# A change to a kernel

A Trainium2 kernel in raw Bass for eight cores. Each change is traced through the code before it is run; then its result is given, and at the end why.

## The inputs

From the reference program:

~~~python
D_MODEL = 1024
BATCH = 32
SEQ = 2048
DEPTH = 1
DEC_BATCH = 32
DEC_SEQ = 64
PAST_LEN = 4096
CHUNK = 64
N_HEADS = 8
HEAD_DIM = 64
ATT_DIM = N_HEADS * HEAD_DIM
BAND_CHUNKS = 8
BAND_PAST = BAND_CHUNKS * CHUNK
MAX_REL = 128
CONV_DIM = 512
CONV_W = 3
D_FF = -(-8 * D_MODEL // (3 * 256)) * 256
IN_DIM = 3 * CONV_DIM + 3 * ATT_DIM + 2 * D_MODEL
RMS_EPS = 1e-6
NEG_INF = -1e30
def setup_inputs(seed: int = 0) -> dict:
    key = jax.random.key(seed)
    ks = jax.random.split(key, 20)
    kv_rows = min(BAND_PAST, PAST_LEN)
    n = jax.random.normal
    f32 = jnp.float32
    return {
        "x_prompt": n(ks[0], (BATCH, SEQ, D_MODEL), f32),
        "x_sample": n(ks[1], (DEC_BATCH, DEC_SEQ, D_MODEL), f32),
        "state_conv": n(ks[2], (DEPTH, DEC_BATCH, CONV_W - 1, CONV_DIM), f32),
        "cache_k": n(ks[3], (DEPTH, DEC_BATCH, kv_rows, N_HEADS, HEAD_DIM), f32),
        "cache_v": n(ks[4], (DEPTH, DEC_BATCH, kv_rows, N_HEADS, HEAD_DIM), f32),
        "g_mix": 1.0 + 0.1 * n(ks[5], (DEPTH, D_MODEL), f32),
        "w_in": n(ks[6], (DEPTH, D_MODEL, IN_DIM), f32) * D_MODEL ** -0.5,
        "w_conv": n(ks[7], (DEPTH, CONV_W, CONV_DIM), f32) * CONV_W ** -0.5,
        "w_conv_out": n(ks[8], (DEPTH, CONV_DIM, D_MODEL), f32) * CONV_DIM ** -0.5,
        "rel_bias": 0.5 * n(ks[9], (DEPTH, N_HEADS, 2 * MAX_REL + 1), f32),
        "w_attn_out": n(ks[10], (DEPTH, ATT_DIM, D_MODEL), f32) * ATT_DIM ** -0.5,
        "w_out": n(ks[11], (DEPTH, D_MODEL, D_MODEL), f32) * D_MODEL ** -0.5,
        "g_ffn": 1.0 + 0.1 * n(ks[12], (DEPTH, D_MODEL), f32),
        "w_ff1": n(ks[13], (DEPTH, D_MODEL, D_FF), f32) * D_MODEL ** -0.5,
        "w_ff3": n(ks[14], (DEPTH, D_MODEL, D_FF), f32) * D_MODEL ** -0.5,
        "w_ff2": n(ks[15], (DEPTH, D_FF, D_MODEL), f32) * D_FF ** -0.5,
        "g_final": 1.0 + 0.1 * n(ks[16], (D_MODEL,), f32),
    }
~~~

## The kernel

This version passes the check below. Parts that the changes do not touch are left out, as marked.

~~~python
import numpy as np
from contextlib import ExitStack
import concourse.bass as bass
import concourse.mybir as mybir
from concourse.bass_utils import run_bass_kernel_spmd
F32 = mybir.dt.float32
BF16 = mybir.dt.bfloat16
AF = mybir.ActivationFunctionType
ALU = mybir.AluOpType
NCORES = 8
D = 1024
DFF = 2816
NH = 8
CD = 512
AD = 512
IN_DIM = 5120
SEQ = 2048
PB = 4
# ... lines 19 to 25 stand in the diff
MASKV = -30000.0
NT = PB * 4 + 1
LAST = NT - 1
KG = [(0, 8), (8, 8), (16, 6)]
class Tile2:
    def __init__(self, h, width):
        self.h = h
# ... lines 33 to 57 stand in the diff
def stores_kv(t):
    return t == LAST or t % 4 == 3
def rows(t):
    return 128 if t < LAST else 64
def cols(t):
    return 512 if t < LAST else 256
def attention_units(t):
    out = []
    for sub in range(4):
        if is_prompt(t):
            ti = t % 4
            blocks = []
            for j in range(5):
                kbg = ti * 4 + sub - 4 + j
                if kbg >= 0:
                    blocks.append((j, ti % 2 if kbg // 4 == ti else (ti - 1) % 2, kbg % 4, 128))
        else:
            blocks = [(j, sub % 2, j, 128) for j in range(4)] + [(4, 2, sub, 64)]
        for h in range(NH):
            out.append((sub, h, blocks))
    return out
def plan_groups():
    order, bank, before = {}, {}, {}
    holder = [None] * 8
    at = [0]
# ... lines 83 to 85 left out
        before[key] = holder[b]
        holder[b] = key
    def turn(key, nb=8):
        b = at[0] % nb
        at[0] = (b + 1) % nb
        book(key, b)
    for sub in range(4):
        turn(("t1", 0, sub))
    for t in range(NT):
# ... lines 95 to 98 left out
        if stores_kv(t):
            for sub in range(4):
                turn(("ks", t, sub))
        for sub in range(4):
            turn(("v", t, sub))
        for c in range(4):
            for j in range(3):
                turn(("conv", t, c, j))
        for m in range(16):
            turn(("g", t, m))
        for i in range(34):
            if t == LAST and i in (10, 18):
                for kb in range(4):
                    turn(("ck", 2 + (i == 18), kb), 2)
# ... lines 113 to 119 left out
        if t + 1 == LAST:
            for s in range(2):
                for kb in range(4):
                    turn(("ck", s, kb))
        for m in range(8):
            turn(("co", t, m))
            turn(("ao", t, m))
        for sub in range(4):
            for hf in range(2):
                turn(("wo", t, sub, hf))
# ... lines 130 to 132 left out
        for i in range(11):
            for jj in range(4):
                turn(("f", t, i, jj))
        if t + 1 < NT:
            for sub in range(4):
                turn(("t1", t + 1, sub))
        for hf in range(2):
            for sub in range(4):
                book(("f2", t, hf, sub), hf * 4 + sub)
    return order, bank, before
def plan_scratch():
    slot, before, nth = {}, {}, {}
    holder = [None] * NSCR
    count = {}
    def book(key):
        s = len(slot) % NSCR
        slot[key] = s
        before[key] = holder[s]
        holder[s] = key
        kind = (key[0] if key[0] not in ("ks", "vs") else "kv", s)
        count[kind] = count.get(kind, 0) + 1
        nth[key] = count[kind]
    def caches(s):
        for kb in range(4):
            book(("ck", s, kb))
            book(("cv", s, kb))
    for t in range(NT):
        if stores_kv(t):
            for sub in range(4):
                book(("ks", t, sub))
            for sub in range(4):
                book(("vs", t, sub))
# ... lines 165 to 178 left out
    return slot, before, nth
def build_program():
    nc = bass.Bass("TRN2", target_bir_lowering=False)
    def din(name, shape):
        return nc.dram_tensor(name, shape, F32, kind="ExternalInput")
    def dout(name, shape):
# ... lines 185 to 226 stand in the diff
            return Tile2(es.enter_context(nc.sbuf_tensor(name, shape, dtp)), width)
        xbuf = [sbt(f"xbuf{i}", [128, 4, 1024], F32) for i in range(2)]
        xn = [sbt(f"xn{i}", [128, 1024], BF16) for i in range(4)]
        junk = sbt("junk", [128, 1024], BF16)
        xnT = sbt("xnT", [128, 8, 512], BF16)
        qT = sbt("qT", [128, 4, 512], BF16)
        kT = [sbt(f"kT{i}", [128, 4, 512], BF16) for i in range(3)]
        va = [sbt(f"va{i}", [128, 4, 768], BF16) for i in range(3)]
        ubuf = [sbt(f"u{i}", [128, 528], F32) for i in range(4)]
# ... lines 236 to 240 left out
        biasT = sbt("biasT", [128, 8, 2, 128], F32)
        cbias = sbt("cbias", [128, 8], F32)
# ... lines 243 to 247 left out
        wring = [sbt(f"wring{i}", [128, 4096], BF16) for i in range(NS)]
        gfin = sbt("gfin", [128, 1024], F32)
        ident = sbt("ident", [128, 128], BF16)
        gmixc = sbt("gmixc", [128, 8], F32)
        gffnc = sbt("gffnc", [128, 8], F32)
        wcT = sbt("wcT", [128, 3, 4], F32)
        epsc = sbt("epsc", [128, 1], F32)
        stats = [[sbt(f"st{n}_{s}", [128, 4], F32) for s in range(4)] for n in range(3)]
        identf = sbt("identf", [128, 128], F32)
        psf, psb = [], []
        for i in range(8):
            h = es.enter_context(nc.psum_tensor(f"ps{i}", [128, 512], F32))
            psf.append(Tile2(h, 512))
            psb.append(Tile2(h.bitcast(BF16), 1024))
        def sem(name):
            return es.enter_context(nc.semaphore(name))
# ... lines 264 to 270 stand in the diff
        cc_done, u_done, tap_done, z_done = sem("cc_done"), sem("u_done"), sem("tap_done"), sem("z_done")
        prefix_done = sem("prefix_done")
        gate_done = sem("gate_done")
        sS_done, plow_done, p_done, rsum_done, o_done = sem("sS_done"), sem("plow_done"), sem("p_done"), sem("rsum_done"), sem("o_done")
# ... lines 275 to 287 stand in the diff
        cs_sem = sem("convstore")
        pk_sem = [sem("ksthrough"), sem("vsthrough")]
        y_sem = [sem(f"ystore{i}") for i in range(8)]
        def norm_no(kind, t, sub):
            if kind == 0:
                return sub + 1 if t == 0 else 4 + 12 * (t - 1) + 4 + sub + 1
            if kind == 1:
                return 4 + 12 * t + sub + 1
            return 4 + 12 * t + (8 if t + 1 < NT else 4) + sub + 1
        def xn_no(kind, t, sub):
            return 8 * t + 4 * kind + sub + 1
        def kv_no(t, sub):
            return 4 * ([x for x in range(NT) if stores_kv(x)].index(t)) + sub + 1
        def wait_evicted(e, key):
# ... lines 302 to 312 left out
            elif kind == "ks":
# ... lines 314 to 319 left out
            elif kind == "conv":
# ... lines 321 to 329 left out
            elif kind == "ck":
                e.wait_ge(ckT_done, 4 * t + key[2] + 1)
            elif kind == "co":
                e.wait_ge(ma_done, 8 * t + key[2] + 1)
            elif kind == "ao":
                e.wait_ge(mb_done, 8 * t + key[2] + 1)
            elif kind == "wo":
# ... lines 337 to 343 left out
        for t in range(NT):
            for i, (sub, h, blocks) in enumerate(attention_units(t)):
                if blocks[0][0] < 3:
                    low_no[t, i] = len(low_no) + 1
        def wait_scratch(e, key):
# ... lines 349 to 352 left out
            if kind in ("ks", "vs"):
# ... lines 354 to 358 left out
            elif kind == "ck":
                e.wait_ge(group_done, order[old])
            elif kind == "cv":
                e.wait_ge(cva_done, 4 * t + old[2] + 1)
            elif kind in ("ma", "mb"):
                e.wait_ge(merged_done, 8 * t + old[2] + 1)
            elif kind == "silu":
                e.wait_ge(h_done, 22 * t + old[2] + 1)
        def w_slot(t, name):
            return (t * NU + unit_no[name]) % NS
# ... lines 369 to 376 stand in the diff
            if name == "k":
                return ("ks", t, 3) if stores_kv(t) else ("k", t, 3)
            if name == "v":
                return ("v", t, 3)
            if name[:4] == "conv":
                return ("conv", t, int(name[4]), 2)
            if name[0] == "g":
                return ("g", t, 4 * int(name[1]) + 3)
            if name in ("co", "ao"):
                return (name, t, 7)
            if name[:2] == "wo":
                return ("wo", t, 3, int(name[2]))
            if name[:2] == "ff":
# ... lines 390 to 392 left out
        for t in range(NT):
            for hf in range(2):
                for kg in range(3):
                    f2_no[t, hf, kg] = len(f2_no) + 1
        f2_done = sem("f2_done")
        def wait_unit_used(e, n):
            end = unit_ends(n // NU, units[n % NU][0])
            if end[0] == "f2part":
                if end[3] == 2:
                    e.wait_ge(group_done, order["f2", end[1], end[2], 3])
                else:
                    e.wait_ge(f2_done, 2 * (2 * end[1] + end[2]) + end[3] + 1)
            else:
                e.wait_ge(group_done, order[end])
        def cur_buf(t):
            return (t % 4) % 2 if is_prompt(t) else 2
# ... lines 409 to 441 stand in the diff
                for c in range(4):
                    load_weights(e, issued)
                    issued += 1
# ... lines 445 to 456 stand in the diff
                if t + 1 < NT:
                    load_x(e, t + 1)
                if t == LAST:
                    load_cache(e, 2)
                    load_cache(e, 3)
                if t + 1 == LAST:
                    load_cache(e, 0)
                    load_cache(e, 1)
                for i in range(21):
                    load_weights(e, issued)
# ... lines 467 to 491 stand in the diff
            for kb in range(4):
                for kind, src, sems in (("ck", ck, ck_sem), ("cv", cv, cv_sem)):
                    key = (kind, s, kb)
                    i = slot[key]
                    wait_scratch(e, key)
                    e.dma_start(out=scr[i].ap(0, [[1, 512]]),
                                in_=bass.AP(src, (s * KVR + kb * 128) * AD, [[AD, 128], [1, AD]])).then_inc(sems[i], 16)
        def pool_program(e):
            e.memset(scr[0].ap(0, [[1, 128]]), 0.0).then_inc(init_done, 1)
            e.wait_ge(init_done, 1)
            e.affine_select(out=scr[0].ap(0, [[1, 128]]), in_=scr[0].ap(0, [[1, 128]]), pattern=[[-1, 128]],
                            compare_op=ALU.not_equal, fill=1.0, base=0, channel_multiplier=1).then_inc(init_done, 1)
            e.memset(epsc.ap(0, [[1, 1]]), EPS).then_inc(init_done, 1)
            for i in range(3):
# ... lines 506 to 517 stand in the diff
                    for sub in range(4):
                        e.wait_ge(ks_done, kv_no(t, sub))
                        store_kv(e, t, sub, ("ks", t, sub), kp, ks)
                    for sub in range(4):
                        e.wait_ge(vs_done, kv_no(t, sub))
                        store_kv(e, t, sub, ("vs", t, sub), vp, vs)
                if is_prompt(t) and t % 4 == 3:
                    for c in range(4):
# ... lines 526 to 542 stand in the diff
                    if t >= 2:
                        e.wait_ge(y_sem[4 * p + sub], 16 * ((t - 2) // 2 + 1))
                    if is_prompt(t):
                        dst = bass.AP(yp, ((t // 4) * SEQ + (t % 4) * 512 + sub * 128) * D, [[D, 128], [1, D]])
                    else:
                        dst = bass.AP(ys, sub * SL * D, [[D, 64], [1, D]])
                    e.dma_start(out=dst, in_=xbuf[p].ap(sub * 1024, [[1, 1024]], pn=rows(t))).then_inc(y_sem[4 * p + sub], 16)
# ... lines 550 to 552 left out
            for i in range(NSCR):
                n = max([slot_nth[k] for k in slot if k[0] in ("ks", "vs") and slot[k] == i])
                e.wait_ge(kv_sem[i], 16 * n)
            e.wait_ge(cs_sem, 16 * stored)
            for i in range(2):
                e.wait_ge(pk_sem[i], 16)
            e.memset(epsc.ap(0, [[1, 1]]), EPS)
        def store_kv(e, t, sub, key, dst_p, dst_s):
# ... lines 561 to 563 left out
            if is_prompt(t):
                d_ap = bass.AP(dst_p, ((t // 4) * KVR + sub * 128) * AD, [[AD, 128], [1, AD]])
            else:
                d_ap = bass.AP(dst_s, (sub * KVR + (KVR - SL)) * AD, [[AD, 64], [1, AD]])
            e.dma_start(out=d_ap, in_=scr[i].ap(0, [[1, 512]], pn=rows(t))).then_inc(kv_sem[i], 16)
        def pe_transposes(e, kind, t, sub):
            key = (("t1", "t2")[kind], t, sub)
            b, n = bank[key], rows(t)
# ... lines 572 to 577 left out
        def pe_feature_group(e, key, t, name, c0, rhs, nk):
            b = bank[key]
            wait_evicted(e, bank_before[key])
            for kc in range(nk):
                ins = e.matmul(psf[b].ap(0, [[1, cols(t)]]), lhsT=w_ap(t, name, kc, c0, 128),
                               rhs=rhs.ap(kc * 512, [[1, cols(t)]]), start=(kc == 0), stop=(kc == nk - 1))
            ins.then_inc(group_done, 1)
        def pe_token_group(e, key, t, name, sub, lhs):
            b, n = bank[key], rows(t)
# ... lines 587 to 591 left out
        def pe_scores(e, t, i):
            sub, h, blocks = attention_units(t)[i]
            nq = rows(t)
            hp, hc = h % 2, h // 2
            for kind, part in (("sa", [x for x in blocks if x[0] < 3]), ("sb", [x for x in blocks if x[0] >= 3])):
# ... lines 597 to 601 left out
                for (j, buf, kb, nk) in part:
                    kcol = kb * 128 if nk == 128 else kb * 64
                    ins = e.matmul(psf[b].ap((j if j < 3 else j - 3) * 128, [[1, nq]], pn=nk),
                                   lhsT=kT[buf].ap(hc * 512 + kcol, [[1, nk]], p0=hp * 64, pn=64),
                                   rhs=qT.ap(hc * 512 + sub * nq, [[1, nq]], p0=hp * 64, pn=64), start=True, stop=True)
                ins.then_inc(group_done, 1)
        def pe_values(e, t, i):
            sub, h, blocks = attention_units(t)[i]
            nq = rows(t)
# ... lines 611 to 616 left out
            for (j, buf, kb, nk) in blocks:
                if j == 0 and nq == 128:
                    parts.append((j, buf, kb, 0, 128, 0, 64))
                    parts.append((j, buf, kb, 64, 64, 64, 64))
                else:
                    parts.append((j, buf, kb, 0, nk, 0, nq))
            for x, (j, buf, kb, k0, kn, q0, qn) in enumerate(parts):
                ins = e.matmul(psf[b].ap(q0, [[1, qn]]),
                               lhsT=va[buf].ap(kb * 768 + hc * 192 + hp * 64, [[1, 128]], p0=k0, pn=kn),
                               rhs=pT[i % 2].ap(j * 128 + q0, [[1, qn]], p0=k0, pn=kn),
                               start=(x == 0), stop=(x == len(parts) - 1), skip_group_check=True)
            ins.then_inc(group_done, 1)
        def pe_cache(e, s):
            for kb in range(4):
                key = ("ck", s, kb)
# ... lines 632 to 638 left out
        def tensor_program(e):
# ... lines 640 to 643 left out
            for t in range(NT):
# ... lines 645 to 651 left out
                if stores_kv(t):
                    for sub in range(4):
                        pe_token_group(e, ("ks", t, sub), t, "k", sub, xnT)
# ... lines 655 to 657 left out
                for c in range(4):
                    wait_weights(e, t, f"conv{c}")
                    for j in range(3):
                        pe_feature_group(e, ("conv", t, c, j), t, f"conv{c}", 128 * j, xnT, 8)
# ... lines 662 to 689 left out
                wait_weights(e, t, "co")
                wait_weights(e, t, "ao")
                e.wait_ge(z_done, 4 * t + 4)
                for m in range(8):
                    pe_feature_group(e, ("co", t, m), t, "co", m * 128, zT, 4)
                    if m == 0:
                        e.wait_ge(o_done, 32 * t + 32)
                    pe_feature_group(e, ("ao", t, m), t, "ao", m * 128, oT, 4)
# ... lines 698 to 700 left out
                for sub in range(4):
                    for hf in range(2):
                        pe_token_group(e, ("wo", t, sub, hf), t, f"wo{hf}", sub, merged)
# ... lines 704 to 707 left out
                for i in range(11):
                    wait_weights(e, t, f"ff{i}")
                    for jj in range(4):
                        pe_feature_group(e, ("f", t, i, jj), t, f"ff{i}", jj * 128, xnT, 8)
                if t + 1 < NT:
# ... lines 713 to 715 left out
                n = rows(t)
                for hf in range(2):
                    for kg, (k0, nk) in enumerate(KG):
                        wait_weights(e, t, f"w2_{hf}_{kg}")
                        for sub in range(4):
                            key = ("f2", t, hf, sub)
                            if kg == 0:
                                wait_evicted(e, bank_before[key])
                            for kc in range(nk):
                                ins = e.matmul(psf[bank[key]].ap(0, [[1, 512]], pn=n),
                                               lhsT=arena_bf.ap((k0 + kc) * 512 + sub * n, [[1, n]]),
                                               rhs=w_ap(t, f"w2_{hf}_{kg}", kc, 0, 512),
                                               start=(kg == 0 and kc == 0), stop=(kg == 2 and kc == nk - 1))
                            if kg == 2:
                                ins.then_inc(group_done, 1)
                        if kg < 2:
                            ins.then_inc(f2_done, 1)
        def act_stats(e, kind, t, sub):
            n, p = rows(t), t % 2
            st = stats[kind][sub]
            x = xbuf[p].ap(sub * 1024, [[1, 1024]], pn=n)
# ... lines 737 to 740 left out
            e.activation(out=st.ap(1, [[1, 1]], pn=n), in_=st.ap(0, [[1, 1]], pn=n), func=AF.Ln, scale=1.0 / D,
                         bias=epsc.ap(0, [[1, 1]], pn=n)).then_inc(ln_done, 1)
# ... lines 743 to 745 left out
        def act_norm(e, kind, t, sub):
            n, p = rows(t), t % 2
# ... lines 748 to 753 left out
            e.activation(out=xn[sub].ap(0, [[1, 1024]], pn=n), in_=xbuf[p].ap(sub * 1024, [[1, 1024]], pn=n), func=AF.Copy,
                         scale=stats[kind][sub].ap(2, [[1, 1]], pn=n)).then_inc(xn_done, 1)
        def act_softmax(e, t, i):
            sub, h, blocks = attention_units(t)[i]
            nq, pb = rows(t), i % 2
# ... lines 759 to 764 left out
            if low:
                e.wait_ge(group_done, order["sa", t, i])
                e.activation(out=pT[pb].ap(low[0] * 128, [[128, len(low)], [1, nq]]),
                             in_=psf[bank["sa", t, i]].ap(low[0] * 128, [[128, len(low)], [1, nq]]), func=AF.Exp,
                             bias=cbias.ap(h, [[1, 1]])).then_inc(plow_done, 1)
            e.wait_ge(sS_done, 32 * t + i + 1)
            parts = [(high[0][0], len(high), 128)] if all(x[3] == 128 for x in high) else [(x[0], 1, x[3]) for x in high]
            for (j0, nj, nk) in parts:
                ins = e.activation(out=pT[pb].ap(j0 * 128, [[128, nj], [1, nq]], pn=nk),
# ... lines 774 to 789 stand in the diff
                                 func=AF.Copy, scale=0.125).then_inc(q_done, 1)
                if stores_kv(t):
                    for sub in range(4):
                        key = ("ks", t, sub)
                        wait_scratch(e, key)
                        e.wait_ge(group_done, order[key])
                        e.activation(out=scr[slot[key]].ap(0, [[1, 512]], pn=rows(t)),
                                     in_=psf[bank[key]].ap(0, [[1, 512]], pn=rows(t)), func=AF.Copy).then_inc(ks_done, 1)
                for c in range(4):
                    key = ("cc", t, c)
                    wait_scratch(e, key)
                    e.wait_ge(group_done, order["conv", t, c, 0])
                    e.activation(out=scr[slot[key]].ap(0, [[1, cols(t)]]),
                                 in_=psf[bank["conv", t, c, 0]].ap(0, [[1, cols(t)]]), func=AF.Copy).then_inc(cc_done, 1)
# ... lines 804 to 807 left out
                    e.activation(out=arena.ap(m * 512, [[1, cols(t)]]), in_=psf[bank["g", t, m]].ap(0, [[1, cols(t)]]),
                                 func=AF.Sigmoid).then_inc(gate_done, 1)
                for i in range(32):
                    act_softmax(e, t, i)
                for sub in range(4):
                    e.wait_ge(x1_done, 8 * t + 2 * sub + 2)
# ... lines 814 to 821 stand in the diff
                        wait_scratch(e, key)
                        e.wait_ge(group_done, order["f", t, i, cc])
                        e.activation(out=scr[slot[key]].ap(0, [[1, cols(t)]]),
                                     in_=psf[bank["f", t, i, cc]].ap(0, [[1, cols(t)]]), func=AF.Silu).then_inc(silu_done, 1)
                for sub in range(4):
                    e.wait_ge(x2_done, 8 * t + 4 + sub + 1)
                    act_stats(e, 2, t, sub)
        def dve_xnT(e, kind, t, sub):
            key = (("t1", "t2")[kind], t, sub)
            n = rows(t)
            g = gffnc if kind else gmixc
# ... lines 833 to 835 left out
        def dve_bias(e, t, i):
            sub, h, blocks = attention_units(t)[i]
            nq, pb = rows(t), i % 2
# ... lines 839 to 843 left out
            for (j0, nj, nk) in parts:
                jj = j0 - 3
                ins = e.tensor_tensor(out=sS[pb].ap(jj * 128, [[128, nj], [1, nq]], pn=nk),
                                      in0=psf[bank["sb", t, i]].ap(jj * 128, [[128, nj], [1, nq]], pn=nk),
                                      in1=biasT.ap((h * 2 + jj) * 128, [[128, nj], [1, nq]], pn=nk), op=ALU.add)
            ins.then_inc(sS_done, 1)
        def dve_normalize(e, t, i):
            sub, h, blocks = attention_units(t)[i]
            nq, hp, hc = rows(t), h % 2, h // 2
# ... lines 853 to 855 left out
            e.reciprocal(out=rsum[i % 2].ap(0, [[1, nq]], p0=d0, pn=64),
                         in_=psf[b].ap(0, [[1, nq]], p0=s0, pn=64)).then_inc(rsum_done, 1)
            e.wait_ge(rsum_done, 32 * t + i + 1)
            e.tensor_tensor(out=oT.ap(hc * 512 + sub * nq, [[1, nq]], p0=d0, pn=64), in0=psf[b].ap(0, [[1, nq]], p0=d0, pn=64),
                            in1=rsum[i % 2].ap(0, [[1, nq]], p0=d0, pn=64), op=ALU.mult).then_inc(o_done, 1)
        def dve_cache(e, s):
            cs = s % 2
            for kb in range(4):
                key = ("ck", s, kb)
# ... lines 865 to 867 left out
                key = ("cv", s, kb)
# ... lines 869 to 874 left out
        def dve_conv(e, t, c):
            nseg, L = (1, 512) if is_prompt(t) else (4, 64)
            W2 = L + 2
            u, TTk = ubuf[c], cols(t)
            k = 4 * t + c + 1
            if is_prompt(t) and t % 4 == 0:
                if t:
                    e.wait_ge(cs_sem, 16 * 4 * (t // 4))
                    e.wait_ge(z_done, k - 4)
                e.memset(u.ap(0, [[1, 2]]), 0.0).then_inc(prefix_done, 1)
            elif is_prompt(t):
                e.wait_ge(z_done, k - 4)
                e.tensor_copy(out=u.ap(0, [[1, 2]]), in_=u.ap(512, [[1, 2]])).then_inc(prefix_done, 1)
            if is_prompt(t):
                e.wait_ge(prefix_done, k)
            e.wait_ge(cc_done, k)
            e.wait_ge(group_done, order["conv", t, c, 1])
            sc, sa = scr[slot["cc", t, c]], scr[slot["acc", t, c]]
            e.tensor_tensor(out=u.ap(2, [[W2, nseg], [1, L]]), in0=psf[bank["conv", t, c, 1]].ap(0, [[L, nseg], [1, L]]),
# ... lines 894 to 900 stand in the diff
            for tap in (1, 2):
                e.wait_ge(tap_done, 3 * (k - 1) + tap)
                e.scalar_tensor_tensor(out=sa.ap(0, [[L, nseg], [1, L]]), in0=u.ap(tap, [[W2, nseg], [1, L]]),
                                       scalar=wcT.ap(tap * 4 + c, [[1, 1]]), in1=sa.ap(0, [[L, nseg], [1, L]]),
                                       op0=ALU.mult, op1=ALU.add).then_inc(tap_done, 1)
            e.wait_ge(tap_done, 3 * k)
            e.wait_ge(group_done, order["conv", t, c, 2])
            e.tensor_tensor(out=zT.ap(c * 512, [[1, TTk]]), in0=psf[bank["conv", t, c, 2]].ap(0, [[1, TTk]]),
                            in1=sa.ap(0, [[1, TTk]]), op=ALU.mult).then_inc(z_done, 1)
        def dve_residual(e, key, t, sub, hf, done):
            x = xbuf[t % 2].ap(sub * 1024 + hf * 512, [[1, 512]], pn=rows(t))
            e.wait_ge(group_done, order[key])
            e.tensor_tensor(out=x, in0=psf[bank[key]].ap(0, [[1, 512]], pn=rows(t)), in1=x, op=ALU.add).then_inc(done, 1)
        def vector_program(e):
# ... lines 915 to 927 stand in the diff
                TTk, n, cur = cols(t), rows(t), cur_buf(t)
                for m in range(4):
                    e.wait_ge(group_done, order["k", t, m])
                    e.tensor_copy(out=kT[cur].ap(m * 512, [[1, TTk]]),
                                  in_=psf[bank["k", t, m]].ap(0, [[1, TTk]])).then_inc(k_done, 1)
                for sub in range(4):
# ... lines 934 to 939 left out
                    if stores_kv(t):
                        key = ("vs", t, sub)
# ... lines 942 to 958 left out
                for m in range(8):
# ... lines 960 to 962 left out
                    e.wait_ge(group_done, order["co", t, m])
                    e.tensor_tensor(out=sa.ap(0, [[1, TTk]]), in0=psf[bank["co", t, m]].ap(0, [[1, TTk]]),
                                    in1=arena.ap(m * 512, [[1, TTk]]), op=ALU.mult).then_inc(ma_done, 1)
                    wait_scratch(e, ("mb", t, m))
                    e.wait_ge(group_done, order["ao", t, m])
                    e.tensor_tensor(out=sb.ap(0, [[1, TTk]]), in0=psf[bank["ao", t, m]].ap(0, [[1, TTk]]),
# ... lines 969 to 973 left out
                for sub in range(4):
                    for hf in range(2):
                        dve_residual(e, ("wo", t, sub, hf), t, sub, hf, x1_done)
# ... lines 977 to 987 left out
                if t + 1 < NT:
                    for sub in range(4):
                        dve_xnT(e, 0, t + 1, sub)
                for hf in range(2):
                    for sub in range(4):
                        dve_residual(e, ("f2", t, hf, sub), t, sub, hf, x2_done)
                for sub in range(4):
                    x = xbuf[t % 2].ap(sub * 1024, [[1, 1024]], pn=n)
                    e.wait_ge(rstd_done, norm_no(2, t, sub))
                    e.scalar_tensor_tensor(out=x, in0=x, scalar=stats[2][sub].ap(2, [[1, 1]], pn=n),
                                           in1=gfin.ap(0, [[1, 1024]], pn=n), op0=ALU.mult, op1=ALU.mult).then_inc(y_done, 1)
        with nc.Block() as block:
            @block.sync
            def _(e):
                sync_program(e)
            @block.gpsimd
            def _(e):
                pool_program(e)
            @block.scalar
            def _(e):
                scalar_program(e)
            @block.vector
            def _(e):
                vector_program(e)
            @block.tensor
            def _(e):
# ... lines 1014 to 1016 left out
_NC_CACHE = {}
def kernel(x_prompt, x_sample, state_conv, cache_k, cache_v, g_mix, w_in, w_conv, w_conv_out,
           rel_bias, w_attn_out, w_out, g_ffn, w_ff1, w_ff3, w_ff2, g_final):
    f = lambda a: np.ascontiguousarray(np.asarray(a, dtype=np.float32))
    if "nc" not in _NC_CACHE:
# ... lines 1022 to 1032 stand in the diff
    for c in range(NCORES):
# ... lines 1034 to 1040 stand in the diff
    res = run_bass_kernel_spmd(nc, in_maps, core_ids=list(range(NCORES)))
    rs = res.results
# ... lines 1043 to 1052 stand in the diff
~~~

## The check

Each version is built for the chip and then run in the instruction-level simulator with its race detector on. The run must end, and the outputs must be finite and agree with the reference within bounds. A version can fail by a data race, a semaphore race, a deadlock, NaN or inf, wrong values, a read of memory that it has not written, or a refusal by the build. The simulator fills memory that was never written with NaN and refuses most reads of bytes that still belong to an earlier tile.

## Change 1, to the kernel above

~~~diff
--- before.py
+++ after.py
@@ -19,7 +19,6 @@
 SB = 4
 SL = 64
 KVR = 512
-RBW = 768
 NS = 4
 NSCR = 5
 EPS = 1e-6
@@ -33,25 +32,25 @@
         self.width = width
     def ap(self, off, dims, p0=0, pn=128):
         return bass.AP(self.h, p0 * self.width + off, [[self.width, pn]] + [list(d) for d in dims])
-def unit_table(w_in, w_co, w_ao, w_out, w1, w3, w2):
-    units = [("q", 8, 512, [(w_in, IN_DIM, 0, 1536, 512, 0)]),
-             ("k", 8, 512, [(w_in, IN_DIM, 0, 2048, 512, 0)]),
-             ("v", 8, 512, [(w_in, IN_DIM, 0, 2560, 512, 0)])]
+def unit_table():
+    units = [("q", 8, 512, [("w_in", 0, 1536, 512, 0)]),
+             ("k", 8, 512, [("w_in", 0, 2048, 512, 0)]),
+             ("v", 8, 512, [("w_in", 0, 2560, 512, 0)])]
     for c in range(4):
-        units.append((f"conv{c}", 8, 384, [(w_in, IN_DIM, 0, 512 + 128 * c, 128, 0),
-                                           (w_in, IN_DIM, 0, 1024 + 128 * c, 128, 128),
-                                           (w_in, IN_DIM, 0, 128 * c, 128, 256)]))
+        units.append((f"conv{c}", 8, 384, [("w_in", 0, 512 + 128 * c, 128, 0),
+                                           ("w_in", 0, 1024 + 128 * c, 128, 128),
+                                           ("w_in", 0, 128 * c, 128, 256)]))
     for g in range(4):
-        units.append((f"g{g}", 8, 512, [(w_in, IN_DIM, 0, 3072 + 512 * g, 512, 0)]))
-    units.append(("co", 4, 1024, [(w_co, D, 0, 0, 1024, 0)]))
-    units.append(("ao", 4, 1024, [(w_ao, D, 0, 0, 1024, 0)]))
+        units.append((f"g{g}", 8, 512, [("w_in", 0, 3072 + 512 * g, 512, 0)]))
+    units.append(("co", 4, 1024, [("w_co", 0, 0, 1024, 0)]))
+    units.append(("ao", 4, 1024, [("w_ao", 0, 0, 1024, 0)]))
     for hf in range(2):
-        units.append((f"wo{hf}", 8, 512, [(w_out, D, 0, 512 * hf, 512, 0)]))
+        units.append((f"wo{hf}", 8, 512, [("w_out", 0, 512 * hf, 512, 0)]))
     for i in range(11):
-        units.append((f"ff{i}", 8, 512, [(w1, DFF, 0, 256 * i, 256, 0), (w3, DFF, 0, 256 * i, 256, 256)]))
+        units.append((f"ff{i}", 8, 512, [("w1", 0, 256 * i, 256, 0), ("w3", 0, 256 * i, 256, 256)]))
     for hf in range(2):
         for kg, (k0, nk) in enumerate(KG):
-            units.append((f"w2_{hf}_{kg}", nk, 512, [(w2, D, 128 * k0, 512 * hf, 512, 0)]))
+            units.append((f"w2_{hf}_{kg}", nk, 512, [("w2", 128 * k0, 512 * hf, 512, 0)]))
     return units
 def is_prompt(t):
     return t < LAST
@@ -185,42 +184,30 @@
         return nc.dram_tensor(name, shape, F32, kind="ExternalOutput")
     xp = din("xp", [PB, SEQ, D])
     xs = din("xs", [SB, SL, D])
-    sconv = din("sconv", [SB, 2, CD])
+    sconv = din("sconv", [4, 128, SB, 2])
     ck = din("ck", [SB, KVR, AD])
     cv = din("cv", [SB, KVR, AD])
-    g_mix = din("g_mix", [D])
-    w_in = din("w_in", [D, IN_DIM])
-    w_conv = din("w_conv", [3, CD])
-    w_co = din("w_co", [CD, D])
-    rbp = din("rbp", [NH, RBW])
-    w_ao = din("w_ao", [AD, D])
-    w_out = din("w_out", [D, D])
-    g_ffn = din("g_ffn", [D])
-    w1 = din("w1", [D, DFF])
-    w3 = din("w3", [D, DFF])
-    w2 = din("w2", [DFF, D])
+    g_mix = din("g_mix", [128, 8])
+    g_ffn = din("g_ffn", [128, 8])
     g_fin = din("g_fin", [D])
+    w_conv = din("w_conv", [128, 3, 4])
+    bias_near = din("bias_near", [128, NH, 2, 128])
+    bias_far = din("bias_far", [128, NH])
+    wu = din("wu", [len(unit_table()), 128, 4096])
     yp = dout("yp", [PB, SEQ, D])
     ys = dout("ys", [SB, SL, D])
-    convp = dout("convp", [PB, 2, CD])
+    convp = dout("convp", [PB, 4, 128, 2])
     kp = dout("kp", [PB, KVR, AD])
     vp = dout("vp", [PB, KVR, AD])
-    convs = dout("convs", [SB, 2, CD])
+    convs = dout("convs", [4, 128, SB, 2])
     ks = dout("ks", [SB, KVR, AD])
     vs = dout("vs", [SB, KVR, AD])
-    units = unit_table(w_in, w_co, w_ao, w_out, w1, w3, w2)
+    units = unit_table()
     NU = len(units)
     unit_no = {u[0]: i for i, u in enumerate(units)}
     wsc = nc.dram_tensor("wsc", [NU, 128, 4096], BF16, kind="Internal")
-    Sdr = nc.dram_tensor("Sdr", [NH, 128, RBW], F32, kind="Internal")
     order, bank, bank_before = plan_groups()
     slot, slot_before, slot_nth = plan_scratch()
-    conv_pieces = []
-    unit_pieces = {}
-    for ui, u in enumerate(units):
-        for piece in u[3]:
-            unit_pieces.setdefault(ui, []).append(len(conv_pieces))
-            conv_pieces.append((ui, piece))
     with ExitStack() as es:
         def sbt(name, shape, dtp):
             width = int(np.prod(shape[1:]))
@@ -264,7 +251,6 @@
         group_done = sem("group_done")
         init_done = sem("init_done")
         ident_done = sem("ident_done")
-        mask_done = sem("mask_done")
         sq_done, ln_done, rstd_done = sem("sq_done"), sem("ln_done"), sem("rstd_done")
         xn_done, xnT_done = sem("xn_done"), sem("xnT_done")
         q_done, k_done, ks_done, v_done, vs_done = sem("q_done"), sem("k_done"), sem("ks_done"), sem("v_done"), sem("vs_done")
@@ -275,13 +261,13 @@
         ckT_done, cva_done = sem("ckT_done"), sem("cva_done")
         ma_done, mb_done, merged_done = sem("ma_done"), sem("mb_done"), sem("merged_done")
         x1_done, silu_done, h_done, x2_done, y_done = sem("x1_done"), sem("silu_done"), sem("h_done"), sem("x2_done"), sem("y_done")
-        conv_sem = [sem(f"wconv{i}") for i in range(16)]
+        keep_sem = [sem(f"wkeep{i}") for i in range(NS)]
         w_sem = [sem(f"wload{i}") for i in range(NS)]
-        x_sem = [sem(f"xload{i}") for i in range(2)]
-        c_sem = [sem(f"const{i}") for i in range(7)]
-        sdr_sem = [sem(f"sdr{i}") for i in range(4)]
-        bias_sem = [sem(f"bias{i}") for i in range(4)]
-        su_sem = sem("sample_u")
+        cast_sem = [sem(f"wcast{i}") for i in range(NS)]
+        x_sem = [sem(f"xload{i}") for i in range(8)]
+        g_sem, gfin_sem, tap_sem = [sem("gmix"), sem("gffn")], sem("gfin"), sem("taps")
+        near_sem, far_sem = sem("bias_near"), sem("bias_far")
+        su_sem = [sem(f"sample_u{c}") for c in range(4)]
         ck_sem = [sem(f"ckload{i}") for i in range(NSCR)]
         cv_sem = [sem(f"cvload{i}") for i in range(NSCR)]
         kv_sem = [sem(f"kvstore{i}") for i in range(NSCR)]
@@ -369,8 +355,12 @@
         def w_ap(t, name, kc, c0, n):
             return wring[w_slot(t, name)].ap(kc * units[unit_no[name]][2] + c0, [[1, n]])
         def wait_weights(e, t, name):
-            n = t * NU + unit_no[name]
-            e.wait_ge(w_sem[n % NS], 16 * (n // NS + 1))
+            wait_unit_loaded(e, t * NU + unit_no[name])
+        def wait_unit_loaded(e, n):
+            if n < NU:
+                e.wait_ge(cast_sem[n % NS], 16 * (n // NS + 1))
+            else:
+                e.wait_ge(w_sem[n % NS], 16 * len(range(n, NU - 1, -NS)))
         def unit_ends(t, name):
             if name == "q":
                 return ("q", t, 3)
@@ -409,33 +399,21 @@
         allow = nc.allow_non_contiguous_dma(reason="small one-time / strided loads")
         allow.__enter__()
         def sync_program(e):
-            e.dma_start(out=gmixc.ap(0, [[1, 8]]), in_=bass.AP(g_mix, 0, [[1, 128], [128, 8]])).then_inc(c_sem[0], 16)
-            e.dma_start(out=gffnc.ap(0, [[1, 8]]), in_=bass.AP(g_ffn, 0, [[1, 128], [128, 8]])).then_inc(c_sem[1], 16)
-            e.dma_start(out=gfin.ap(0, [[1, 1024]]), in_=bass.AP(g_fin, 0, [[0, 128], [1, 1024]])).then_inc(c_sem[2], 16)
-            for j in range(3):
-                e.dma_start(out=wcT.ap(j * 4, [[1, 4]]), in_=bass.AP(w_conv, j * CD, [[1, 128], [128, 4]])).then_inc(c_sem[3 + j], 16)
-            e.dma_start(out=cbias.ap(0, [[1, 8]]), in_=bass.AP(rbp, RBW - 1, [[0, 128], [RBW, 8]])).then_inc(c_sem[6], 16)
             load_x(e, 0)
-            for n in range(NS):
+            e.dma_start(out=gmixc.ap(0, [[1, 8]]), in_=bass.AP(g_mix, 0, [[8, 128], [1, 8]])).then_inc(g_sem[0], 16)
+            e.dma_start(out=wcT.ap(0, [[1, 12]]), in_=bass.AP(w_conv, 0, [[12, 128], [1, 12]])).then_inc(tap_sem, 16)
+            e.dma_start(out=biasT.ap(0, [[1, 2048]]), in_=bass.AP(bias_near, 0, [[2048, 128], [1, 2048]])).then_inc(near_sem, 16)
+            e.dma_start(out=cbias.ap(0, [[1, 8]]), in_=bass.AP(bias_far, 0, [[8, 128], [1, 8]])).then_inc(far_sem, 16)
+            e.dma_start(out=gffnc.ap(0, [[1, 8]]), in_=bass.AP(g_ffn, 0, [[8, 128], [1, 8]])).then_inc(g_sem[1], 16)
+            e.dma_start(out=gfin.ap(0, [[1, 1024]]), in_=bass.AP(g_fin, 0, [[0, 128], [1, 1024]])).then_inc(gfin_sem, 16)
+            for n in range(NU):
+                if n == 11:
+                    load_x(e, 1)
+                keep_weights(e, n)
+            for n in range(NU, NU + NS):
                 load_weights(e, n)
-            for h in range(NH):
-                if h >= 4:
-                    e.wait_ge(sdr_sem[h % 4], 16)
-                e.dma_start(out=bass.AP(Sdr, h * 128 * RBW, [[RBW, 128], [1, RBW]]),
-                            in_=bass.AP(rbp, h * RBW, [[0, 128], [1, RBW]])).then_inc(sdr_sem[h % 4], 16)
-            for i in range(4):
-                e.wait_ge(sdr_sem[i], 32)
-            for h in range(NH):
-                for jj in range(2):
-                    i = h * 2 + jj
-                    if i >= 4:
-                        e.wait_ge(bias_sem[i % 4], 16 * (i // 4))
-                    off = h * 128 * RBW + 128 * (1 - jj) + 127
-                    e.dma_start(out=biasT.ap(i * 128, [[1, 128]]),
-                                in_=bass.AP(Sdr, off, [[RBW - 1, 128], [1, 128]])).then_inc(bias_sem[i % 4], 16)
-            issued = NS
-            su = 0
-            for t in range(NT):
+            issued = NU + NS
+            for t in range(1, NT):
                 for name in ("q", "k", "v"):
                     load_weights(e, issued)
                     issued += 1
@@ -445,12 +423,8 @@
                     if not is_prompt(t):
                         e.wait_ge(z_done, 4 * (t - 1) + c + 1)
                         e.wait_ge(cs_sem, 16 * 16)
-                        for s in range(SB):
-                            if su:
-                                e.wait_ge(su_sem, 16 * su)
-                            e.dma_start(out=ubuf[c].ap(s * 66, [[1, 2]]),
-                                        in_=bass.AP(sconv, s * 2 * CD + c * 128, [[1, 128], [CD, 2]])).then_inc(su_sem, 16)
-                            su += 1
+                        e.dma_start(out=ubuf[c].ap(0, [[66, SB], [1, 2]]),
+                                    in_=bass.AP(sconv, c * 1024, [[8, 128], [2, SB], [1, 2]])).then_inc(su_sem[c], 16)
                 for g in range(4):
                     load_weights(e, issued)
                     issued += 1
@@ -462,30 +436,34 @@
                 if t + 1 == LAST:
                     load_cache(e, 0)
                     load_cache(e, 1)
-                for i in range(21):
+                for i in range(19):
                     load_weights(e, issued)
                     issued += 1
         def load_x(e, t):
             p = t % 2
-            if t >= 2:
-                for sub in range(4):
+            for sub in range(4):
+                if t >= 2:
                     e.wait_ge(y_sem[4 * p + sub], 16 * ((t - 2) // 2 + 1))
-            if is_prompt(t):
-                src = bass.AP(xp, ((t // 4) * SEQ + (t % 4) * 512) * D, [[D, 128], [128 * D, 4], [1, D]])
-                e.dma_start(out=xbuf[p].ap(0, [[1024, 4], [1, 1024]]), in_=src).then_inc(x_sem[p], 16)
-            else:
-                src = bass.AP(xs, 0, [[D, 64], [SL * D, 4], [1, D]])
-                e.dma_start(out=xbuf[p].ap(0, [[1024, 4], [1, 1024]], pn=64), in_=src).then_inc(x_sem[p], 16)
+                if is_prompt(t):
+                    src = bass.AP(xp, ((t // 4) * SEQ + (t % 4) * 512 + sub * 128) * D, [[D, 128], [1, D]])
+                else:
+                    src = bass.AP(xs, sub * SL * D, [[D, 64], [1, D]])
+                e.dma_start(out=xbuf[p].ap(sub * 1024, [[1, 1024]], pn=rows(t)), in_=src).then_inc(x_sem[4 * p + sub], 16)
+        def unit_size(n):
+            return units[n % NU][1] * units[n % NU][2]
+        def keep_weights(e, n):
+            sz = unit_size(n)
+            wait_unit_loaded(e, n)
+            e.dma_start(out=bass.AP(wsc, n * 128 * 4096, [[4096, 128], [1, sz]]),
+                        in_=wring[n % NS].ap(0, [[1, sz]])).then_inc(keep_sem[n % NS], 16)
         def load_weights(e, n):
             if n >= NT * NU:
                 return
-            ui = n % NU
-            if n < NU:
-                for p in unit_pieces[ui]:
-                    e.wait_ge(conv_sem[p % 16], 16 * (p // 16 + 1))
-            if n >= NS:
-                wait_unit_used(e, n - NS)
-            sz = units[ui][1] * units[ui][2]
+            ui, sz = n % NU, unit_size(n)
+            wait_unit_used(e, n - NS)
+            if n - NS < NU:
+                e.wait_ge(keep_sem[n % NS], 16 * ((n - NS) // NS + 1))
+            e.wait_ge(keep_sem[ui % NS], 16 * (ui // NS + 1))
             e.dma_start(out=wring[n % NS].ap(0, [[1, sz]]),
                         in_=bass.AP(wsc, ui * 128 * 4096, [[4096, 128], [1, sz]])).then_inc(w_sem[n % NS], 16)
         def load_cache(e, s):
@@ -506,12 +484,13 @@
                 e.memset(va[i].ap(64, [[768, 4], [192, 4], [1, 64]]), 1.0).then_inc(init_done, 1)
             for i in range(2):
                 e.memset(pT[i].ap(64, [[1, 64]], p0=0, pn=64), 0.0).then_inc(init_done, 1)
-            for p, (ui, (src, rl, row0, col0, npc, dcol0)) in enumerate(conv_pieces):
-                if p >= 16:
-                    e.wait_ge(conv_sem[p % 16], 16 * (p // 16))
-                nk, ncols = units[ui][1], units[ui][2]
-                e.dma_start(out=bass.AP(wsc, ui * 128 * 4096 + dcol0, [[4096, 128], [ncols, nk], [1, npc]]),
-                            in_=bass.AP(src, row0 * rl + col0, [[rl, 128], [128 * rl, nk], [1, npc]])).then_inc(conv_sem[p % 16], 16)
+            for n in range(NU):
+                sz = unit_size(n)
+                if n >= NS:
+                    wait_unit_used(e, n - NS)
+                    e.wait_ge(keep_sem[n % NS], 16 * (n // NS))
+                e.dma_start(out=wring[n % NS].ap(0, [[1, sz]]),
+                            in_=bass.AP(wu, n * 128 * 4096, [[4096, 128], [1, sz]])).then_inc(cast_sem[n % NS], 16)
             stored = 0
             for t in range(NT):
                 if stores_kv(t):
@@ -526,17 +505,16 @@
                         e.wait_ge(u_done, 4 * t + c + 1)
                         if stored:
                             e.wait_ge(cs_sem, 16 * stored)
-                        e.dma_start(out=bass.AP(convp, (t // 4) * 2 * CD + c * 128, [[1, 128], [CD, 2]]),
+                        e.dma_start(out=bass.AP(convp, ((t // 4) * 4 + c) * 256, [[2, 128], [1, 2]]),
                                     in_=ubuf[c].ap(512, [[1, 2]])).then_inc(cs_sem, 16)
                         stored += 1
                 if not is_prompt(t):
                     for c in range(4):
                         e.wait_ge(u_done, 4 * t + c + 1)
-                        for s in range(SB):
-                            e.wait_ge(cs_sem, 16 * stored)
-                            e.dma_start(out=bass.AP(convs, s * 2 * CD + c * 128, [[1, 128], [CD, 2]]),
-                                        in_=ubuf[c].ap(s * 66 + 64, [[1, 2]])).then_inc(cs_sem, 16)
-                            stored += 1
+                        e.wait_ge(cs_sem, 16 * stored)
+                        e.dma_start(out=bass.AP(convs, c * 1024, [[8, 128], [2, SB], [1, 2]]),
+                                    in_=ubuf[c].ap(64, [[66, SB], [1, 2]])).then_inc(cs_sem, 16)
+                        stored += 1
                 for sub in range(4):
                     p = t % 2
                     e.wait_ge(y_done, 4 * t + sub + 1)
@@ -774,16 +752,17 @@
                                    in_=sS[pb].ap((j0 - 3) * 128, [[128, nj], [1, nq]], pn=nk), func=AF.Exp)
             ins.then_inc(p_done, 1)
         def scalar_program(e):
-            for dst, src, s in ((ks, ck, pk_sem[0]), (vs, cv, pk_sem[1])):
-                e.dma_start(out=bass.AP(dst, 0, [[KVR * AD, SB], [1, (KVR - SL) * AD]]),
-                            in_=bass.AP(src, SL * AD, [[KVR * AD, SB], [1, (KVR - SL) * AD]])).then_inc(s, 16)
             e.wait_ge(init_done, 8)
-            e.wait_ge(x_sem[0], 16)
             for sub in range(4):
+                e.wait_ge(x_sem[sub], 16)
                 act_norm(e, 0, 0, sub)
-            e.wait_ge(c_sem[6], 16)
+            e.wait_ge(far_sem, 16)
             for t in range(NT):
                 p = t % 2
+                if t == 2:
+                    for dst, src, s in ((ks, ck, pk_sem[0]), (vs, cv, pk_sem[1])):
+                        e.dma_start(out=bass.AP(dst, 0, [[KVR * AD, SB], [1, (KVR - SL) * AD]]),
+                                    in_=bass.AP(src, SL * AD, [[KVR * AD, SB], [1, (KVR - SL) * AD]])).then_inc(s, 16)
                 for m in range(4):
                     e.wait_ge(group_done, order["q", t, m])
                     e.activation(out=qT.ap(m * 512, [[1, cols(t)]]), in_=psf[bank["q", t, m]].ap(0, [[1, cols(t)]]),
@@ -814,8 +793,8 @@
                     act_norm(e, 1, t, sub)
                 for i in range(11):
                     if i == 4 and t + 1 < NT:
-                        e.wait_ge(x_sem[1 - p], 16 * ((t + 1) // 2 + 1))
                         for sub in range(4):
+                            e.wait_ge(x_sem[4 * (1 - p) + sub], 16 * ((t + 1) // 2 + 1))
                             act_norm(e, 0, t + 1, sub)
                     for cc in range(2):
                         key = ("silu", t, 2 * i + cc)
@@ -894,7 +873,7 @@
                             in1=sc.ap(0, [[L, nseg], [1, L]]), op=ALU.mult).then_inc(u_done, 1)
             e.wait_ge(u_done, k)
             if not is_prompt(t):
-                e.wait_ge(su_sem, 16 * SB * (c + 1))
+                e.wait_ge(su_sem[c], 16)
             wait_scratch(e, ("acc", t, c))
             e.tensor_scalar(out=sa.ap(0, [[L, nseg], [1, L]]), in0=u.ap(0, [[W2, nseg], [1, L]]),
                             scalar1=wcT.ap(c, [[1, 1]]), scalar2=None, op0=ALU.mult).then_inc(tap_done, 1)
@@ -915,13 +894,12 @@
             e.wait_ge(init_done, 2)
             e.tensor_copy(out=ident.ap(0, [[1, 128]]), in_=scr[0].ap(0, [[1, 128]])).then_inc(ident_done, 1)
             e.tensor_copy(out=identf.ap(0, [[1, 128]]), in_=scr[0].ap(0, [[1, 128]])).then_inc(ident_done, 1)
-            for i in range(4):
-                e.wait_ge(bias_sem[i], 16 * 4)
-            e.memset(biasT.ap(128, [[256, 8], [1, 64]], p0=64, pn=64), MASKV).then_inc(mask_done, 1)
-            e.wait_ge(mask_done, 1)
-            for i in range(7):
-                e.wait_ge(c_sem[i], 16)
             e.wait_ge(init_done, 8)
+            e.wait_ge(g_sem[0], 16)
+            e.wait_ge(g_sem[1], 16)
+            e.wait_ge(tap_sem, 16)
+            e.wait_ge(near_sem, 16)
+            e.wait_ge(gfin_sem, 16)
             for sub in range(4):
                 dve_xnT(e, 0, 0, sub)
             for t in range(NT):
@@ -1022,11 +1000,25 @@
         _NC_CACHE["nc"] = build_program()
     nc = _NC_CACHE["nc"]
     rb = np.asarray(rel_bias, dtype=np.float32)[0]
-    idx = np.minimum(np.arange(RBW) + 1, 256)
-    rbp = f(rb[:, idx])
-    shared = dict(g_mix=f(g_mix)[0], w_in=f(w_in)[0], w_conv=f(w_conv)[0], w_co=f(w_conv_out)[0], rbp=rbp,
-                  w_ao=f(w_attn_out)[0], w_out=f(w_out)[0], g_ffn=f(g_ffn)[0], w1=f(w_ff1)[0], w3=f(w_ff3)[0],
-                  w2=f(w_ff2)[0], g_fin=f(g_final))
+    far = f(np.broadcast_to(rb[:, 256], (128, NH)))
+    k, q = np.arange(128)[:, None], np.arange(128)[None, :]
+    near = np.empty((128, NH, 2, 128), np.float32)
+    for j in range(2):
+        near[:, :, j] = rb[:, np.minimum(q - k + 128 * (1 - j) + 128, 256)].transpose(1, 0, 2)
+    near[64:, :, 1, :64] = MASKV
+    weights = dict(w_in=f(w_in)[0], w_co=f(w_conv_out)[0], w_ao=f(w_attn_out)[0], w_out=f(w_out)[0],
+                   w1=f(w_ff1)[0], w3=f(w_ff3)[0], w2=f(w_ff2)[0])
+    table = unit_table()
+    wu = np.zeros((len(table), 128, 4096), np.float32)
+    for n, (_, nk, ncols, pieces) in enumerate(table):
+        tiled = wu[n, :, :nk * ncols].reshape(128, nk, ncols)
+        for (name, row, col, npc, at) in pieces:
+            block = weights[name][row:row + 128 * nk, col:col + npc]
+            tiled[:, :, at:at + npc] = block.reshape(nk, 128, npc).transpose(1, 0, 2)
+    by_partition = lambda a: f(f(a)[0].reshape(8, 128).T)
+    taps = f(f(w_conv)[0].reshape(3, 4, 128).transpose(2, 0, 1))
+    shared = dict(g_mix=by_partition(g_mix), g_ffn=by_partition(g_ffn), g_fin=f(g_final), w_conv=taps,
+                  bias_near=near, bias_far=far, wu=wu)
     xpf, xsf = f(x_prompt), f(x_sample)
     scf, ckf, cvf = f(state_conv)[0], f(cache_k)[0], f(cache_v)[0]
     in_maps = []
@@ -1034,7 +1026,7 @@
         m = dict(shared)
         m["xp"] = xpf[c * PB:(c + 1) * PB]
         m["xs"] = xsf[c * SB:(c + 1) * SB]
-        m["sconv"] = scf[c * SB:(c + 1) * SB]
+        m["sconv"] = f(scf[c * SB:(c + 1) * SB].reshape(SB, 2, 4, 128).transpose(2, 3, 0, 1))
         m["ck"] = np.ascontiguousarray(ckf[c * SB:(c + 1) * SB].reshape(SB, KVR, AD))
         m["cv"] = np.ascontiguousarray(cvf[c * SB:(c + 1) * SB].reshape(SB, KVR, AD))
         in_maps.append(m)
@@ -1043,10 +1035,11 @@
     cat = lambda k: np.concatenate([np.asarray(r[k], dtype=np.float32) for r in rs], axis=0)
     y_p = cat("yp")
     y_s = cat("ys")
-    conv_p = cat("convp")[None]
+    conv_p = f(cat("convp").transpose(0, 3, 1, 2)).reshape(1, NCORES * PB, 2, CD)
     k_p = cat("kp").reshape(1, NCORES * PB, KVR, NH, 64)
     v_p = cat("vp").reshape(1, NCORES * PB, KVR, NH, 64)
-    conv_s = cat("convs")[None]
+    conv_s = cat("convs").reshape(NCORES, 4, 128, SB, 2).transpose(0, 3, 4, 1, 2)
+    conv_s = f(conv_s).reshape(1, NCORES * SB, 2, CD)
     k_s = cat("ks").reshape(1, NCORES * SB, KVR, NH, 64)
     v_s = cat("vs").reshape(1, NCORES * SB, KVR, NH, 64)
     return (y_p, y_s, conv_p, k_p, v_p, conv_s, k_s, v_s)
~~~

### Trace

1. Hunks in order.
   - `RBW` goes.
   - `unit_table` names its sources and drops the row lengths.
   - The DRAM tensors are re-laid: `sconv`, gains, taps, `bias_near`, `bias_far`, `wu`, `convp`, `convs`. `Sdr` and the piece lists go.
   - Semaphores: `mask_done`, `conv_sem`, `c_sem`, `sdr_sem` and `bias_sem` go. `keep_sem[4]`, `cast_sem[4]`, `x_sem[8]`, `g_sem`, `gfin_sem`, `tap_sem`, `near_sem`, `far_sem` and `su_sem[4]` come.
   - `wait_weights` splits at `NU` between `cast_sem` and `w_sem`.
   - The sync preamble now loads constants, runs `keep_weights` over `NU` units, then loads `NS` more. Its tile loop starts at 1.
   - The sample prefix becomes one DMA per `c`.
   - `range(21)` becomes `range(19)` in the sync tile loop.
   - `load_x` works per `sub`; `keep_weights` is new; `load_weights` has new waits.
   - Pool casts units straight into `wring`; the conv stores are merged.
   - The scalar engine moves the cache pass-through to t == 2 and waits per `sub`.
   - Vector start-up waits change and the mask memset goes.
   - The host builds `near`, `far` and `wu`, and transposes the conv outputs.

2. Unit count. q, k, v give 3; conv 4 makes 7; g 4 makes 11; co and ao make 13; wo makes 15; ff 11 makes 26; w2 6 makes 32. So `NU` = 32 and `NT * NU` = 544. Since 32 is a multiple of `NS` = 4, unit u always uses slot u % 4.

3. Cast and keep for tile 0. Pool casts n = 0..3 without a wait. Unit 4 waits for unit 0's use and `keep_sem[0]` >= 16; sync's keep 0 waits `cast_sem[0]` >= 16. Unit 31 waits `keep_sem[3]` >= 112, which are the keeps of 3, 7, ..., 27, seven of them. Can two DMAs in flight share one semaphore? Cast n + 4 follows keep n, and keep n + 4 follows cast n + 4, so each semaphore has one at a time. The f32 to bf16 cast is issued from GpSimd, where the Trainium skill's DMA page puts casts; the keep is bf16 to bf16 on SP.

4. Reload. n = 32 waits for unit 28's use and `keep_sem[0]` >= 16*(28//4 + 1) = 128, all eight keeps of that slot. PE then waits `w_sem[0]` >= 16*len(range(32, 31, -4)) = 16; for 36 it is 32. The overwrite, the DRAM read-back and the counts are all covered.

5. Start-up cycles. Pool holds its queue until unit 31, which needs unit 27 used in tile 0. Does tile 0 need a Pool store? `stores_kv(0)` is false, and the `y` stores of tile 0 come after its own last weights. PE transposes tile 1 before w2, so x of tile 1 is needed: `load_x(e, 1)` is issued at n == 11, before unit 26 is reached. No cycle there.

6. Constants and bias. The removed mask memset is replaced by `near[64:, :, 1, :64] = MASKV`, the same partitions 64..127 and columns 64..127's counterpart 0..63 at offset 128 of each head. The index `q - k + 128*(1 - j) + 128` matches the old skew: old offset 128*(1-jj) + 127 + q - k, plus 1 from `arange(RBW) + 1`. Vector waits `near_sem`, `tap_sem`, both `g_sem` entries and `gfin_sem`; scalar waits `far_sem` before `cbias` is read. Each has a reader-side wait.

7. Sample conv. `ubuf[c].ap(0, [[66, SB], [1, 2]])` writes columns 0-1, 66-67, 132-133 and 198-199, after `z_done` and `cs_sem` >= 256, which equals the 16 prompt stores. Vector waits `su_sem[c]` >= 16, one DMA each. The store reads 64 + 66s, ending at 263 of 528.

8. The trip count in the sync loop. Each tile t >= 1 issues 3 (`("q", "k", "v")`), 4 for conv, 4 for g, then `for i in range(19):`. That sums to 30, while a tile consumes 32. Before the loop, `issued = NU + NS` = 36. Could other loads make up the two? The tile loop is printed in full between the diff and the listing, and no other `load_weights` call stands in it. The total reaches 36 + 16*30 = 516, so units 516..543 are never loaded. Unit 516 is 16*32 + 4, conv1 of tile 16; `wait_unit_loaded` there asks `w_sem[0]` >= 16*122, and only 121 loads (32 through 512) exist on that slot.

9. Does it stick earlier? At tile t the loop begins at 36 + 30(t-1) and has issued 11 units by `load_x(e, t + 1)`, so the highest index is 30t + 16. That `load_x` waits `y_sem` of tile t-1, whose last unit is 32t - 1.
   - t = 1: highest 46, needed 31. Fine.
   - t = 8: start 246, highest 256, needed 255. Fine.
   - t = 9: start 276, highest 286, needed 287.

   At t = 9, `load_x(e, 10)` waits `y_sem[0]` >= 16*(8//2 + 1) = 80, the fifth store of parity 0 (tiles 0, 2, 4, 6, 8).

10. Following tile 8. Its `w2_1_2` is unit 8*32 + 31 = 287, slot 3. PE waits `w_sem[3]` >= 16*len(range(287, 31, -4)) = 16*64, but sync has issued only 35, ..., 283 there, 63 loads. Without that unit the hf = 1 `f2` groups never finish, `dve_residual` waits on `group_done`, `y_done` for tile 8 does not come, and Pool never issues its store. Sync is stopped at `load_x(e, 10)` in front of the load of 287. Sync waits on Pool, Pool on Vector, Vector on PE, PE on sync: a closed ring on every schedule.

11. Remaining places. `load_x` waits on its own sub's `y_sem` before each write from t = 2 on, and scalar waits `x_sem[4 * (1 - p) + sub]` at 16*((t+1)//2 + 1), one load per parity turn. The pass-through writes rows 0..447 of `ks` and `vs`, disjoint from the sample stores at 448. The host transposes of `convp` and `convs` follow the DRAM shapes.

12. Weighing. The staging through cast, keep and reload closes, and so do the new constant loads. The shortened load loop falls two units a tile behind, and from tile 9 on the ring of step 10 cannot be broken. Tiles before it have nothing failing in the printed lines. The forecast is a run that stops with the engines waiting on each other.

Verdict before the run: it deadlocks (chance of passing: 2 in 100).

### Result

The version deadlocked.

~~~text
DeadlockException: Deadlock detected!
simulate(): machine quiescent with 5 timeline(s) still parked — deadlock:
  Core 0: DVE waits for PE, PE waits for SP, SP waits for PL, PL waits for DVE.
  Core 0: DVE is stuck at I-13448 (EventSemaphore, just before kernel.py:892): group_done (Sem100) is 1940 and must be >= 1941. PE I-32370 (Matmult, kernel.py:703) would add 1, but comes 6 instructions after I-32364, where PE is stuck; 1771 more instructions would add to it.
  Core 0: PE is stuck at I-32364 (EventSemaphore, just before kernel.py:703): wload3 (Sem141) is 1008 and must be >= 1024. SP I-967 (DMACopy, kernel.py:467) would add 16, but comes 10 instructions after I-957, where SP is stuck; 57 more instructions would add to it.
  Core 0: SP is stuck at I-957 (EventSemaphore, just before kernel.py:451): ystore0 (Sem182) is 64 and must be >= 80. PL I-2033 (DMACopy, kernel.py:527) would add 16, but comes 2 instructions after I-2031, where PL is stuck; 4 more instructions would add to it.
  Core 0: PL is stuck at I-2031 (EventSemaphore, just before kernel.py:527): y_done (Sem133) is 32 and must be >= 33. DVE I-13457 (TensorScalarPtr, kernel.py:975) would add 1, but comes 9 instructions after I-13448, where DVE is stuck; 35 more instructions would add to it.
  Core 0: ACT is stuck at I-5695 (EventSemaphore, just before kernel.py:716): x2_done (Sem132) is 68 and must be >= 69. DVE I-13449 (TensorTensor, kernel.py:892) would add 1, but comes 1 instruction after I-13448, where DVE is stuck; 67 more instructions would add to it.
~~~

## Trying a fix

Steps 8 to 10 found this fault. PE's wload3, 1008 against 1024, is the missing load of unit 287; SP stands at ystore0, 64 against 80, inside load_x(e, 10). The count range(19) starts the ring; 3 + 4 + 4 + 21 = 32 restores one tile's supply.

~~~diff
--- before.py
+++ after.py
@@ -437,5 +437,5 @@
                     load_cache(e, 0)
                     load_cache(e, 1)
-                for i in range(19):
+                for i in range(21):
                     load_weights(e, issued)
                     issued += 1
~~~

Each pass now issues 32 units, so the loop ends at 36 + 16*32 = 548 and load_weights drops everything from 544 up. Before load_x(e, t + 1) the highest unit issued is 32t + 14, above the 32t - 1 that tile t-1 needs. No count or space changes elsewhere. Tiles 9 to 16, the sample conv prefix and the merged stores now run for the first time; their printed waits agree, so a hidden second fault is a small risk. Chance of passing: 94 in 100.

The patched version passed the check.

The run confirms that 32 loads a trip let all 17 tiles finish with outputs within bounds; the patched version was not run on a chip. The patch cures the fault: it adds no wait and gives up nothing, since the casts, the kept units and the loop start at tile 1 all stay.

## Why change 1 failed

The rule comes from the code: a load must not sit behind a wait that its own data must satisfy. Before the change each trip, tile 0 included, issued 11 + 21 = 32 units from `issued = NS`, so the highest index at `load_x(e, t + 1)` was already 32t + 14. A chip would hang too (not run); the Trainium skill's page on debugging hangs names unsatisfiable semaphore waits as a usual cause.

The trace in hindsight. Step 8 found the short count, and steps 9 and 10 decided where it bites; all three hold when recounted. Step 8's end state, 121 loads against 122 for unit 516, is correct arithmetic but is not reached, because the ring closes at tile 8. The tile 1 transposes before w2 in step 5 rest partly on left-out lines; the ring of step 10 does not depend on them. The patched version, which changes only this count, shows that the staging, constant and conv changes of steps 3 to 7 and 11 hide no failure that the check can see.

To carry over. When the loads of a loop are re-counted, or its prologue moved, add up the units issued per trip against those consumed per tile, then check at each blocking wait on that queue that every load needed to satisfy it has already been issued.
